# Transformer block: windowed attention, mLSTM, output projection and seven-product feed-forward

A Trainium2 kernel in Tile, and a series of changes to it. Each change is traced through the code, then its result is given.

The kernel normalises 2048 rows under a computed modulation, projects them, runs windowed attention beside an mLSTM, mixes both through `w_out`, and finishes with a feed-forward part built from seven block products. Products that need near-fp32 accuracy split each operand into high and low F32R parts, and `mm3` accumulates three matmuls in a PSUM bank; the tags `g`, `a`, `b`, `c`, `d` use all eight banks. Python generators in `fill` and `norms` interleave the phases: each `yield` marks a step that `pull` or `next` advances, which fixes the code order, and the PE follows that order under `manual_schedule`. Large results pass between phases through DRAM tiles such as `hop_d`, `og_d` and `x1_d`. Tile derives the semaphores and reuses a tag's slots once all accesses of the earlier tile are done.

## The inputs

The reference program's inputs, by name, type and shape:

~~~text
x: float32 [1, 2048, 1024]
c: float32 [1, 1024]
w_mod: float32 [1, 1024, 6144]
b_mod: float32 [1, 6144]
g_norm1: float32 [1, 1024]
w_in: float32 [1, 1024, 2832]
conv_w: float32 [1, 3, 1024]
conv_b: float32 [1, 1024]
b_gates: float32 [1, 16]
sink: float32 [1, 8]
g_attn_out: float32 [1, 512]
g_mlstm_out: float32 [1, 512]
w_out: float32 [1, 1024, 1024]
g_norm2: float32 [1, 1024]
w_ffn_in: float32 [1, 1024, 5632]
w_ffn_out: float32 [1, 2816, 1024]
g_final: float32 [1024]
~~~

## The kernel

This version passes the check below. Parts that the changes do not touch are left out, as marked.

~~~python
import math
from collections import deque
from contextlib import ExitStack
from itertools import chain, islice
import concourse.bass as bass
import concourse.tile as tile
from concourse import mybir
from concourse.masks import make_identity
from concourse._compat import with_exitstack
F32 = mybir.dt.float32
F32R = mybir.dt.float32r
BF16 = mybir.dt.bfloat16
I32 = mybir.dt.int32
AF = mybir.ActivationFunctionType
ALU = mybir.AluOpType
MUL, ADD, SUB, MAX, MIN = ALU.mult, ALU.add, ALU.subtract, ALU.max, ALU.min
PSUM = bass.MemoryType.PSUM
DRAM = bass.MemoryType.DRAM
P = 128
T = 2048
D = 1024
KT = D // P
NT = T // P
NB = T // 512
DFF = 2816
HA, KV, HD = 8, 2, 64
HM = 4
EPS = 1e-6
NEG = -1e30
C_QA, C_KA, C_VA, C_QM, C_KM, C_VM, C_OM, C_G = 0, 512, 640, 768, 1280, 1792, 2304, 2816
# ... lines 31 to 35 left out
):
# ... lines 37 to 41 left out
    cp = ctx.enter_context(tc.tile_pool(name="const", bufs=1))
    dp = ctx.enter_context(tc.tile_pool(name="dram", bufs=1, space=DRAM))
    pp = ctx.enter_context(tc.tile_pool(name="psum", bufs=2, space=PSUM))
    def bank(tag, name):
        return pp.tile([P, 512], F32, tag=tag, name=name, bufs={"g": 2, "a": 2, "b": 1, "c": 2, "d": 1}[tag])
    def mm3(o, lh, ll, rh, rl, first, last):
        pe.matmul(o, lh, rh, start=first, stop=False)
        pe.matmul(o, lh, rl, start=False, stop=False)
        pe.matmul(o, ll, rh, start=False, stop=last)
    vst_d = dp.tile([T, KV, 2, HD], F32, name="vst_d")
    vaug_d = dp.tile([T, HM, 129], F32, name="vaug_d")
    qk_d = dp.tile([2, HM, NB, P, 512], F32, name="qk_d")
    qst_d = dp.tile([HA, P, T], F32, name="qst_d")
    kst_d = dp.tile([KV, 2, P, T], F32, name="kst_d")
    mxa_d = dp.tile([NT, 512, P], F32, name="mxa_d")
    mxm_d = dp.tile([HM, NT, P, P], F32, name="mxm_d")
    og_d = dp.tile([NT, HM, P, P], F32, name="og_d")
    x1_d = dp.tile([T, D], F32, name="x1_d")
    st_d = dp.tile([2, P], F32, name="st_d")
    rw_d = dp.tile([3, P], F32, name="rw_d")
    bc_d = dp.tile([HM, NT, 4, P], F32, name="bc_d")
    gate_d = dp.tile([2, D], F32, name="gate_d")
    hop_d = dp.tile([2, 7, 4, P, 512], F32, name="hop_d")
    a_d = dp.tile([7, DFF // P // 2, P, 2, 512], F32, name="a_d")
    ident = cp.tile([P, P], F32, name="ident")
    make_identity(nc, ident)
    ones_r = cp.tile([P, P], F32R, name="ones_r")
    dve.memset(ones_r.bitcast(F32), 1.0)
    ones = ones_r.bitcast(F32)
    cols = cp.tile([P, 112], F32, name="cols")
    sc_col = cp.tile([P, KT], F32, name="sc_col")
    mod = cp.tile([P, 6, KT], F32, name="mod")
    gs1 = cp.tile([P, KT], F32, name="gs1")
    gs2 = cp.tile([P, KT], F32, name="gs2")
    cvw = cp.tile([P, 3, KT], F32, name="cvw")
    cvb = cp.tile([P, KT], F32, name="cvb")
    gml = cp.tile([P, HM], F32, name="gml")
    O_C, O_G1, O_G2, O_CB, O_CW, O_BM, O_GA, O_GM = 0, 8, 16, 24, 32, 56, 104, 108
    def rsqrt(pl, v, n, d, tag, bufs=2):
        vv, hh, yi, a = (pl.tile([P, n], dt, tag=tag + i, name=tag + i, bufs=bufs)
                         for i, dt in (("v", F32), ("h", F32), ("y", I32), ("a", F32)))
        y = yi.bitcast(F32)
        dve.tensor_scalar(vv, v, 1.0 / d, EPS, MUL, ADD)
        dve.tensor_scalar(yi, vv.bitcast(I32), -0.5, 1597463007.0, MUL, ADD)
        dve.tensor_scalar(hh, vv, -0.5, None, MUL)
        for _ in range(3):
            dve.tensor_tensor(a, y, y, MUL)
            dve.tensor_tensor(a, a, hh, MUL)
            dve.scalar_tensor_tensor(y, a, 1.5, y, ADD, MUL)
        return y
    fill = deque()
    def pull(n=1):
        while n > 0 and fill:
            if next(fill[0], None) is None:
                fill.popleft()
            else:
                n -= 1
    def finish_fill(g):
        while any(f is g for f in fill):
            pull()
    def split(src, hi, lo):
        act.activation(hi, src, AF.Copy)
        dve.tensor_tensor(lo, src, hi.bitcast(F32), SUB)
    xs, s2s = ExitStack(), ExitStack()
    hp = ctx.enter_context(tc.tile_pool(name="big", bufs=1, side="left"))
    def big(i, name, shape=(P, 2, 512), dt=F32R):
        return hp.tile(list(shape), dt, tag=f"big{i}", name=name)
    class Kt:
        def __init__(self, n, name):
            self.t = [[big(8 * n + 4 * z + i, name) for i in range(4)] for z in range(2)]
        def __call__(self, z, k, sl=slice(None)):
            return self.t[z][k // 2][:, k % 2, sl]
    hT = []
    def normalised(pl, xt, on_act=False):
        ssq = pl.tile([P, 4], F32, tag="ssq", name="ssq")
        for i in range(4):
            jk = pl.tile([P, D], BF16, tag="junk", name="junk", bufs=1)
            act.activation(jk, xt[i], AF.Square, accum_out=ssq[:, i:i + 1])
        r = rsqrt(pl, ssq, 4, D, "rs")
        for i in range(4):
            if on_act:
                act.activation(xt[i], xt[i], AF.Copy, scale=r[:, i:i + 1])
            else:
                dve.tensor_scalar(xt[i], xt[i], r[:, i:i + 1], None, MUL)
    def turned(t, xt, k, tag, gs, shift):
        ps = bank(tag, "trn")
        for i in range(4):
            pe.transpose(ps[:, i * P:(i + 1) * P], xt[i][:, k * P:(k + 1) * P], ident)
        act.activation(t, ps, AF.Identity, bias=shift[:, k:k + 1], scale=gs[:, k:k + 1])
    def norm_block(pl, xt, gs, shift, dst):
        normalised(pl, xt)
        for k in range(KT):
            t = pl.tile([P, 512], F32, tag="ntmp", name="ntmp", bufs=2)
            turned(t, xt, k, "bd"[k % 2], gs, shift)
            dve.tensor_copy(dst(0, k), t)
            dve.tensor_tensor(dst(1, k), t, dst(0, k).bitcast(F32), SUB)
            yield True
    wm_slots = deque(range(8, 16))
    def load_mod(m, z):
        r = []
        for k in range(0, KT, 2):
            w = big(wm_slots[0], "wmod", (P, 2, 512), F32)
            wm_slots.rotate(-1)
            sp.dma_start(w, w_mod[k * P:(k + 2) * P, m * D + z * 512:m * D + (z + 1) * 512]
                         .rearrange("(k p) c -> p k c", p=P))
            r.append(w)
        return r
    def mod_sum(pl, m, z, ws_, n_pe):
        acc = pl.tile([P, 512], F32, tag="macc", name="macc")
        for k in range(n_pe, KT):
            w = ws_[k // 2][:, k % 2, :]
            if k == n_pe:
                dve.tensor_scalar(acc, w, sc_col[:, k:k + 1], None, MUL)
            else:
                dve.scalar_tensor_tensor(acc, w, sc_col[:, k:k + 1], acc, MUL, ADD)
        if n_pe:
            ps = bank("b", "modrow")
            for k in range(n_pe):
                pe.matmul(ps[:1, :], sc_col[:, k:k + 1], ws_[k // 2][:, k % 2, :], start=k == 0, stop=False)
            pe.matmul(ps[:1, :], ones[:, 0:1], acc, start=False, stop=True)
            row = pl.tile([1, 512], F32, tag="mrow", name="mrow", bufs=1)
            act.activation(row, ps[:1, :], AF.Copy)
            ps = bank("b", "modps")
            for k in range(4):
                pe.matmul(ps[:, k:k + 1], row[:, k * P:(k + 1) * P], ones[:1, 0:1], start=True, stop=True)
        else:
            ps = bank("d", "modps")
            for k in range(4):
                pe.matmul(ps[:, k:k + 1], acc[:, k * P:(k + 1) * P], ones[:, 0:1], start=True, stop=True)
        mod_bias(m, z, ps)
    def mod_bias(m, z, ps):
        o = O_BM + m * KT + 4 * z
        dve.tensor_tensor(mod[:, m, 4 * z:4 * z + 4], ps[:, :4], cols[:, o:o + 4], ADD)
    wslots = deque()
    def load_w(src, shape, gate=None):
        pl, i = wslots[0]
        wslots.rotate(-1)
        r = pl.tile([P, D], F32, tag="wraw", name="wraw", bufs=1)
        hi = pl.tile([P, D], F32R, tag=f"w{i}h", name="whi", bufs=1)
        lo = pl.tile([P, D], F32R, tag=f"w{i}l", name="wlo", bufs=1)
# ... lines 182 to 188 left out
    def proj_cols(c0):
        return load_w(w_in[:, c0:c0 + P].rearrange("(k p) c -> p k c", p=P), (KT, P))
    maskb = cp.tile([P, 2, P], F32, name="maskb")
    s1 = xs.enter_context(tc.tile_pool(name="sx", bufs=2, side="left", reuse_waits="tile"))
    with tc.tile_pool(name="sw", bufs=2, side="right", reuse_waits="tile") as sw:
        c8 = s1.tile([8, P], F32, name="c8", bufs=1)
        rows = s1.tile([112, P], F32, name="rows", bufs=1)
# ... lines 196 to 202 left out
        cc8 = s1.tile([P, KT], F32, name="cc8", bufs=1)
        th = s1.tile([P, KT], F32, name="th", bufs=1)
# ... lines 205 to 215 left out
        pool.affine_select(maskb[:, 0, :], maskb[:, 0, :], pattern=[[1, P]], compare_op=ALU.is_ge,
                           fill=NEG, base=0, channel_multiplier=-1)
        pool.affine_select(maskb[:, 1, :], maskb[:, 1, :], pattern=[[-1, P]], compare_op=ALU.is_ge,
                           fill=NEG, base=0, channel_multiplier=1)
        bg = sw.tile([P, 16], F32, name="bg", bufs=1)
        sp.dma_start(bg, b_gates[0].partition_broadcast(P))
        def load_x(n):
            r = []
            for i in range(4):
                t = (big(20 + 4 * n + i, "xt", (P, D), F32) if n in (1, 2) else
                     s1.tile([P, D], F32, tag="x4", name="xt", bufs=4))
                sp.dma_start(t, x[(4 * n + i) * P:(4 * n + i + 1) * P, :])
                r.append(t)
            return r
        NA, NV = 272, 384
        wh = sw.tile([P, KT, NA + NV], F32R, name="wnh", bufs=1)
        wl = sw.tile([P, KT, NA + NV], F32R, name="wnl", bufs=1)
        BD = (slice(0, 4), slice(4, 8))
        def start_mod(z):
            for m in (1, 0):
                if (m, z) not in wm:
                    wm[m, z] = load_mod(m, z)
            for m, n_pe in ((1, 0), (0, 4)):
                mod_sum(s1, m, z, wm[m, z], n_pe)
            dve.scalar_tensor_tensor(gs1[:, BD[z]], mod[:, 1, BD[z]], 1.0, cols[:, O_G1 + 4 * z:O_G1 + 4 * z + 4], ADD, MUL)
        def load_nat(z):
            w4 = w_in[z * 512:(z + 1) * 512].rearrange("(k p) c -> p k c", p=P)
            r = [big(16 + 4 * z, "wnr", (P, 4, 144), F32)] + [big(17 + 4 * z + i, "wnr", (P, 2, 512), F32) for i in range(2)]
            sp.dma_start(r[0][:, :, 0:128], w4[:, :, C_VA:C_VA + 128])
            sp.dma_start(r[0][:, :, 128:144], w4[:, :, C_G:C_G + 16])
            for i in range(2):
                sp.dma_start(r[1 + i], w4[:, 2 * i:2 * i + 2, C_VM:C_VM + 512])
            return r
        def split_nat(z, r):
            ks = BD[z]
            act.activation(wh[:, ks, :144], r[0], AF.Copy)
            dve.tensor_tensor(wl[:, ks, :144], r[0], wh[:, ks, :144].bitcast(F32), SUB)
            for i in range(4):
                k, v = 4 * z + i, r[1 + i // 2][:, i % 2]
                act.activation(wh[:, k, 144:], v, AF.Copy)
                (pool, dve)[i % 2].tensor_tensor(wl[:, k, 144:], v, wh[:, k, 144:].bitcast(F32), SUB)
        def norm1(n, xt):
            hT.append(Kt(n, f"hT{n}"))
            return norm_block(s1, xt, gs1, mod[:, 0, :], hT[n])
        wrow = deque(["big24", "big25", "big26", "big27"])
        def mod_row(m):
            for z in range(2):
                acc = sw.tile([P, 512], F32, tag="macc", name="macc", bufs=1)
                for k in range(0, KT, 2):
                    w = (hp if "b" in wrow[0] else sw if "m" in wrow[0] else wp).tile([P, 2, 512], F32, tag=wrow[0], name="wmod", bufs=1)
# ... lines 266 to 273 left out
                hi = sw.tile([P, 512], F32R, tag="macch", name="macch", bufs=1)
                lo = sw.tile([P, 512], F32R, tag="maccl", name="maccl", bufs=1)
                split(acc, hi, lo)
                yield True
                ps = bank("c", "modrow")
                pe.matmul(ps, ones_r, hi, start=True, stop=False)
                pe.matmul(ps, ones_r, lo, start=False, stop=True)
                row = sw.tile([P, 512], F32, tag="macch", name="mrow", bufs=1)
                act.activation(row, ps, AF.Copy)
# ... lines 283 to 288 left out
        def nat_mm(n, i, pa, pv, ks):
            for o, cs in ((pa[:, :NA], slice(0, NA)), (pv[:, :NV], slice(NA, NA + NV))):
                for k in ks:
                    lh, ll = (hT[n](s, k, slice(i * P, (i + 1) * P)) for s in (0, 1))
                    mm3(o, lh, ll, wh[:, k, cs], wl[:, k, cs], k == 0, k == KT - 1)
        gn = cp.tile([P, 2, 2, HM, NT], F32, name="gn")
# ... lines 295 to 308 left out
        for n in range(NB):
# ... lines 310 to 313 left out
            if n + 2 == NB:
# ... lines 315 to 317 left out
                wp = ctx.enter_context(tc.tile_pool(name="w", bufs=1, side="left", reuse_waits="tile"))
# ... lines 319 to 322 left out
            for i in range(4):
                tt = 4 * n + i
                if n:
                    next(vecs, None)
                if n == 0 and i < 3:
                    pa, pv = ops[i]
                    nat_mm(n, i, pa, pv, range(4, KT))
# ... lines 330 to 332 left out
                vs = sw.tile([P, KV, 2, HD], F32R, tag="vs", name="vs", bufs=1)
                va = sw.tile([P, HM, 129], F32, tag="va", name="va")
                pav = pa[:, :128].rearrange("p (k d) -> p k d", k=KV)
                act.activation(vs[:, :, 0, :], pav, AF.Copy)
                dve.tensor_tensor(vs[:, :, 1, :], pav, vs[:, :, 0, :].bitcast(F32), SUB)
                dve.tensor_tensor(gn[:, :, :, :, tt], pa[:, 128:144].rearrange("p (d y h) -> p y d h", d=2, y=2), bgv, ADD)
                act.activation(va[:, 0, :128], pa[:, 144:272], AF.Copy)
                act.activation(va[:, 1:, :128], pv[:, :384].rearrange("p (h d) -> p h d", d=128), AF.Copy)
# ... lines 341 to 347 left out
    s2 = s2s.enter_context(tc.tile_pool(name="s2", bufs=2, side="right", reuse_waits="tile"))
    rT, wT, eT, dec = (s2.tile([P, P], F32, name=n, bufs=1) for n in ("rT", "wT", "eT", "dec"))
    def proj_mm(ps, w, n):
        for k in range(KT):
            for i in range(3):
                pe.matmul(ps, w[i == 2][:, k, :], hT[n](i == 1, k), start=(k == 0 and i == 0),
                          stop=(k == KT - 1 and i == 2))
                yield True
    def conv_tile(j, h, w=None):
# ... lines 357 to 359 left out
        edge = s2.tile([P, 2 * NB], F32, tag="edge", name="edge")
        prev = None
        def finish(a, n):
            t = s2.tile([P, 512], F32, tag="ctanh", name="ctanh")
            act.activation(t, a, AF.Tanh)
            dve.scalar_tensor_tensor(a, t, 1.0, a, ADD, MUL)
            sp.dma_start(qk_d[j, h, n], a)
        for n in range(NB):
            ps = bank("g", "gps")
            yield from proj_mm(ps, w, n)
            a = s2.tile([P, 512], F32, tag="cacc", name="cacc", bufs=3)
# ... lines 371 to 380 left out
    def qk_att(pl, tags, j):
        w = proj_cols(C_QA + j * P)
        for n in range(NB):
# ... lines 384 to 386 left out
            hi = pl.tile([P, 512], F32R, tag=tags[0][0], name="qhi", bufs=tags[0][1])
            lo = pl.tile([P, 512], F32R, tag=tags[1][0], name="qlo", bufs=tags[1][1])
# ... lines 389 to 400 left out
    def o_tiles(heads, blocks, ws_):
        if not ws_:
            ws_.extend(proj_cols(C_OM + h * P) for h in heads)
        for n in blocks:
            for h, w in zip(heads, ws_):
                ps = bank("g", "gps")
                yield from proj_mm(ps, w, n)
                t = wp.tile([P, 512], F32, tag="oth", name="oth")
                act.activation(t, ps, AF.Tanh, scale=0.5)
                sp.dma_start(og_d[4 * n:4 * n + 4, h].rearrange("c p t -> p c t"), t.rearrange("p (c t) -> p c t", c=4))
    later = []
    def tick():
        due = [f for k, f in later if k <= 0]
        later[:] = [[k - 1, f] for k, f in later if k > 0]
        for f in due:
            f()
    def mlstm(h, nb, nf):
        DS = float(128 ** -0.5)
        row = lambda d, cc: d * 64 + h * NT + cc
        cb = s2.tile([P, NT, 129], F32, tag="cb", name="cb", bufs=1)
        eTv = eT.rearrange("p (d r) -> p d r", d=2)
        def load_v(n):
            va = s2.tile([P, 4, 129], F32, tag="mv", name="mv", bufs=2)
            sp.dma_start(va, vaug_d[n * 512:(n + 1) * 512, h, :].rearrange("(c p) d -> p c d", p=P))
            return va
        def load_qk(j, n):
            t = s2.tile([P, 512], F32, tag="mqk", name="mqk", bufs=4)
            sp.dma_start(t, qk_d[j, h, n])
            return t
        def load_bc(cc):
            bc = s2.tile([P, 4, P], F32, tag="bc", name="bc", bufs=3)
            sp.dma_start(bc.rearrange("p j t -> p (j t)"), bc_d[h, cc].rearrange("j t -> (j t)").partition_broadcast(P))
            return bc
        def k_chunk(k_c, va_c, d, cc):
            tp = bank("a", "ktp")
            pe.transpose(tp[:, :P], k_c, ident)
            kn = s2.tile([P, P], F32, tag="kn", name="kn", bufs=3)
            act.activation(kn, tp[:, :P], AF.Copy)
            vw = s2.tile([P, 129], F32, tag="vw", name="vw", bufs=3)
            rr = row(d, cc)
            act.activation(vw, va_c, AF.Copy, scale=wT[:, rr:rr + 1])
            return kn, vw
        def kv_mm(kn, vw):
            kvp = bank("b", "kvp")
            pe.matmul(kvp[:, :129], kn, vw, start=True, stop=True)
            return kvp
# ... lines 447 to 471 left out
        def scores(cc):
# ... lines 473 to 480 left out
            ng = s2.tile([P, 2, P], F32, tag="ng", name="ng")
# ... lines 482 to 485 left out
            qs = s2.tile([P, 2, P], F32, tag="qs", name="qs")
# ... lines 487 to 489 left out
            sc = s2.tile([P, 2, P], F32, tag="sc", name="sc")
# ... lines 491 to 493 left out
        def products(cc, sc, qs, va_c, kv, cf):
            n, i = divmod(cc, 4)
            cn = None
            if kv:
                kvp = kv_mm(*kv)
                cn = s2.tile([P, 129], F32, tag="cf", name="cf")
# ... lines 500 to 512 left out
            if i == 0:
                out_[n] = (s2.tile([P, 4, P], F32, tag="hst", name="hst"), s2.tile([P, 4], F32, tag="mssq", name="mssq"))
            hst, ssq = out_[n]
            den = s2.tile([P, 2], F32, tag="den", name="den")
            rd = s2.tile([P, 2], F32, tag="rd", name="rd")
# ... lines 518 to 523 left out
            jk = s2.tile([P, P], BF16, tag="mjk", name="mjk", bufs=1)
# ... lines 525 to 530 left out
        def store(n, hst):
            tp = bank("a", "htp")
            for i in range(4):
                pe.transpose(tp[:, i * P:(i + 1) * P], hst[:, i, :], ident)
            og = s2.tile([P, 512], F32, tag="og", name="og", bufs=1)
            act.activation(og, tp, AF.Copy, scale=gml[:, h:h + 1])
            sp.dma_start(mxm_d[h, 4 * n:4 * n + 4].rearrange("c p t -> p c t"), og.rearrange("p (c t) -> p c t", c=4))
# ... lines 538 to 546 left out
    def att_loads(bi, kv):
        k0, k1 = max(0, bi - 1), min(NT - 1, bi + 1)
        nk = k1 - k0 + 1
        ks = slice(k0 * P, (k1 + 1) * P)
        q = s3.tile([P, 4, P], F32R, tag="aq", name="aq")
        sp.dma_start(q.bitcast(F32), qst_d[kv * 4:kv * 4 + 4, :, bi * P:(bi + 1) * P].rearrange("h p t -> p h t"))
        kk = s3.tile([P, 2, 3 * P], F32R, tag="ak", name="ak")
        sp.dma_start(kk[:, :, :nk * P].bitcast(F32), kst_d[kv, :, :, ks].rearrange("z p t -> p z t"))
        v = s3.tile([P, 3, P], F32R, tag="av", name="av", bufs=4)
        sp.dma_start(v[:, :nk, :].bitcast(F32), vst_d[ks, kv].rearrange("(n p) z d -> p n (z d)", p=P))
        return bi, kv, nk, (k0 - bi + 1) * P, q, kk, v
    class Unit:
        def __init__(self, bi, kv, nk, j0, q, kk, v):
            self.bi, self.kv, self.nk, self.j0, self.q, self.kk, self.v = bi, kv, nk, j0, q, kk, v
            self.NK = nk * P
            self.nmx = s3.tile([P, 4], F32, tag="nmx", name="nmx")
            self.rs = s3.tile([P, 4], F32, tag="ars", name="ars")
            self.p, self.pt = [], []
        def score(self, g):
# ... lines 566 to 569 left out
            p = s3.tile([P, 3 * P], F32, tag="ap", name="ap", bufs=8)
# ... lines 571 to 575 left out
        def normalize(self):
            dn = s3.tile([P, 4], F32, tag="adn", name="adn")
            dve.tensor_tensor(dn, self.nmx, skb[:, self.kv * 4:self.kv * 4 + 4], ADD)
            act.activation(dn, dn, AF.Exp)
            dve.tensor_tensor(dn, dn, self.rs, ADD)
            dve.reciprocal(dn, dn)
            for g in range(4):
                pool.tensor_scalar(self.p[g][:, :self.NK], self.p[g][:, :self.NK], dn[:, g:g + 1], 0.0, MUL, ADD)
        def transpose(self, i):
            if i >= self.nk:
                return
            tp = bank("ccb"[i], "atp")
            for g in range(4):
                pe.transpose(tp[:, g * P:(g + 1) * P], self.p[g][:, i * P:(i + 1) * P], ident)
            hi = s3.tile([P, 512], F32R, tag="apth", name="apth", bufs=3)
            lo = s3.tile([P, 512], F32R, tag="aptl", name="aptl", bufs=3)
            split(tp, hi, lo)
            self.pt.append((hi, lo))
        def values(self, i):
# ... lines 595 to 601 left out
            if i == self.nk - 1:
                t = s3.tile([64, 512], F32, tag="at", name="at")
# ... lines 604 to 611 left out
    t2 = s2.tile([P, 512], F32, tag="cacc", name="gt2", bufs=3)[:, :P]
    dve.memset(s2.tile([P, 512], F32, tag="ctanh", name="gt3")[:, 0:1], 0.0)
    gbig = s2.tile([P, NT, 129], F32, tag="cb", name="gates", bufs=1)
    free = iter(range(NT))
    def gt(name, w=1):
        t = gbig[:, next(free), :P]
        return t if w == 1 else t[:, :w]
# ... lines 619 to 644 left out
    sr = s2.tile([1, 2, P], F32, name="sr", bufs=1)
    sp.dma_start(sr, st_d.rearrange("(o j) r -> o j r", o=1))
    mn = s2.tile([1, P], F32, name="mn", bufs=1)
    rw = s2.tile([1, 3, P], F32, name="rw", bufs=1)
# ... lines 649 to 678 left out
    def gates_end():
        ps = bank("c", "gps2")
        for j, s in enumerate((r, wr, em)):
            pe.transpose(ps[:, j * P:(j + 1) * P], s, ident)
        for j, o in enumerate((rT, wT, eT)):
            dve.tensor_copy(o, ps[:, j * P:(j + 1) * P])
    hand = ExitStack()
    hand.enter_context(tc.manual_schedule(engines={mybir.EngineType.PE}))
    convs = [[conv_tile(j, h, w_first if h == 0 and j == 1 else None) for j in (1, 0)] for h in range(HM)]
    for h in range(HM):
        fill.extend(convs[h])
    pull(165)
    gates_end()
    tags2 = (("cacc", 3), ("ctanh", 2))
    first = [qk_att(s2, tags2, j) for j in (4, 0, 1, 2)]
    fill.extend(first)
    for h in range(HM):
        for g in convs[h]:
            finish_fill(g)
        pull(60)
        mlstm(h, 3, 8)
    for _ in range(6):
        tick()
        pull(4)
    for g in first:
        finish_fill(g)
    assert not fill and not later
    s2s.close()
    s3s, mxs = ExitStack(), ExitStack()
    s3 = s3s.enter_context(tc.tile_pool(name="s3", bufs=2, side="right", reuse_waits="tile"))
    bias = s3.tile([P, HA, 3 * P], BF16, name="abias", bufs=1)
    skb = s3.tile([P, HA], F32, name="skb", bufs=1)
    nsk = s3.tile([P, HA], F32, name="nsk", bufs=1)
    sp.dma_start(skb, sink[0].partition_broadcast(P))
    dve.tensor_scalar(nsk, skb, -1.0, None, MUL)
    dd = s3.tile([P, 3 * P], F32, tag="ap", name="dd", bufs=8)
    d2 = s3.tile([P, 3 * P], F32, tag="ap", name="d2", bufs=8)
    pool.iota(dd, pattern=[[1, 3 * P]], base=-P, channel_multiplier=-1, allow_small_or_imprecise_dtypes=True)
    dve.scalar_tensor_tensor(d2, dd, -1.0, dd, MUL, MAX)
    pool.affine_select(d2, d2, pattern=[[1, 3 * P]], compare_op=ALU.is_ge, fill=-NEG, base=0, channel_multiplier=-1)
    pool.affine_select(d2, d2, pattern=[[-1, 3 * P]], compare_op=ALU.is_ge, fill=-NEG, base=2 * P, channel_multiplier=1)
    for h in range(HA):
        dve.tensor_scalar(bias[:, h, :], d2, -(2.0 ** -(h + 1)), None, MUL)
    tags3 = (("qhi", 2), ("qlo", 2))
    second = [qk_att(s3, tags3, j) for j in (3,)]
    fill.extend(second)
    BO = tuple(reversed(range(NB)))
    TO = [4 * n + i for n in BO for i in range(4)]
    wo23 = []
    lasts = [o_tiles((2, 3), (n,), wo23) for n in BO]
    fill.extend([o_tiles((h,), range(NB), []) for h in (0, 1)] + lasts)
    order = [(bi, kv) for kv in range(KV) for bi in range(NT)]
    ahead = att_loads(*order[0])
    pull(44)
    u1 = u2 = None
    for s_ in range(len(order) + 2):
        if s_ + 1 == NT:
            for g in second:
                finish_fill(g)
        u0 = None
        if s_ < len(order):
            u0 = Unit(*ahead)
            if s_ + 1 < len(order):
                ahead = att_loads(*order[s_ + 1])
        for g in range(4):
            if u0:
                u0.score(g)
            pull(1)
            if u2 and g < 3:
                u2.values(g)
        if u0:
            u0.normalize()
        pull(1)
        for i in range(3):
            if u1:
                u1.transpose(i)
            pull(2 if i < 2 else 1)
        u2, u1 = u1, u0
    s3s.close()
    xp = ctx.enter_context(tc.tile_pool(name="xp", bufs=2, side="left", reuse_waits="tile"))
    mx = mxs.enter_context(tc.tile_pool(name="mx", bufs=2, side="right", reuse_waits="tile"))
    def mix_load(tt):
        raw = mx.tile([P, KT, P], F32, tag="mraw", name="mraw")
        sp.dma_start(raw[:, 0:4, :], mxa_d[tt].rearrange("(k p) t -> p k t", p=P))
        sp.dma_start(raw[:, 4:8, :], mxm_d[:, tt].rearrange("h p t -> p h t"))
        og = mx.tile([P, 4, P], F32, tag="og", name="og", bufs=1)
        sp.dma_start(og, og_d[tt].rearrange("h p t -> p h t"))
        xr = mx.tile([P, D], F32, tag="xr", name="xr")
        sp.dma_start(xr, x[tt * P:(tt + 1) * P, :])
        sq = mx.tile([P, 4, P], F32, tag="msq", name="msq", bufs=1)
        act.activation(sq, raw[:, 0:4, :], AF.Square)
        ss = mx.tile([P, P], F32, tag="mss", name="mss", bufs=1)
        dve.tensor_reduce(ss, sq.rearrange("p k t -> p t k"), axis=mybir.AxisListType.X, op=ADD)
        return tt, raw, og, xr, ss
    def mix_scale(tt, raw, og, xr, ss):
        ps = bank("b", "aps")
        pe.matmul(ps[:, :P], ones, ss, start=True, stop=True)
        r = rsqrt(mx, ps[:, :P], P, 512, "ar", 1)
        dve.scalar_tensor_tensor(raw[:, 4:8, :], og, 1.0, raw[:, 4:8, :], ADD, MUL)
        for k in range(4):
            dve.scalar_tensor_tensor(raw[:, k, :], raw[:, k, :], cols[:, O_GA + k:O_GA + k + 1], r, MUL, MUL)
        mh = mx.tile([P, KT, P], F32R, tag="mh", name="mh")
        ml = mx.tile([P, KT, P], F32R, tag="ml", name="ml")
        for ks in (slice(4, 8), slice(0, 4)):
            act.activation(mh[:, ks, :], raw[:, ks, :], AF.Copy)
        for e, ks in ((pool, slice(4, 8)), (dve, slice(0, 4))):
            e.tensor_tensor(ml[:, ks, :], raw[:, ks, :], mh[:, ks, :].bitcast(F32), SUB)
        return tt, xr, mh, ml
    wo = []
    def w_out_half(j):
        js = slice(j * 512, (j + 1) * 512)
        wo.append(Kt(3 - j, f"wo{j}"))
        for k in range(0, KT, 2):
            r = xp.tile([P, 2, 512], F32, tag="xt", name="wor", bufs=4)
            sp.dma_start(r, w_out[k * P:(k + 2) * P, js].rearrange("(k p) c -> p k c", p=P))
            hi, lo = (wo[j].t[z][k // 2] for z in range(2))
            pool.tensor_tensor(r, r, g1b[:, js].unsqueeze(1).to_broadcast([P, 2, 512]), MUL)
            act.activation(hi, r, AF.Copy)
            dve.tensor_tensor(lo, r, hi.bitcast(F32), SUB)
            pull(11)
    finish_fill(lasts[0])
    g1b = wp.tile([P, D], F32, tag="wraw", name="g1b", bufs=1)
    sp.dma_start(g1b, gate_d[0].partition_broadcast(P))
    mixes = deque([mix_load(TO[0])])
    pull(12)
    nxt = mix_scale(*mixes.popleft())
    mixes.append(mix_load(TO[1]))
    w_out_half(0)
    finish_fill(lasts[1])
    w_out_half(1)
    while fill:
        pull()
    OPS = ("B11", "B21", "T2", "T3", "T1", "T4", "B22")
    def norm2(hh, z, tags):
        n = BO[2 * hh + z]
        xt = [xp.tile([P, D], F32, tag="xt", name="x1t", bufs=4) for _ in range(4)]
        for i in range(4):
            sp.dma_start(xt[i], x1_d[(4 * n + i) * P:(4 * n + i + 1) * P, :])
        normalised(xp, xt, True)
        e = dve if hh else pool
        op = {o: hop_d[hh, i] for i, o in enumerate(OPS)}
        new = lambda: xp.tile([P, 512], F32, tag="n2", name="n2", bufs=5)
        for _ in range(4):
            yield True
        if z == 0:
            for k in range(KT):
                t = new()
                turned(t, xt, k, tags[k % 2], gs2, mod[:, 3, :])
                sp.dma_start(op["B11" if k < 4 else "B21"][k % 4], t)
                yield True
        else:
            for k in range(4):
                if hh == 0:
                    (b11, b21), (b12, b22) = ((w[:, 0, :], w[:, 1, :]) for w in (
                        wp.tile([P, 2, 512], F32, tag=f"w{i}{'hl'[k % 2]}", name="n2w", bufs=1) for i in range(2)))
                else:
                    b11, b21, b12, b22 = (new() for _ in range(4))
                t3 = new()
                sp.dma_start(b11, op["B11"][k])
                sp.dma_start(b21, op["B21"][k])
                turned(b12, xt, k, tags[0], gs2, mod[:, 3, :])
                yield True
                turned(b22, xt, k + 4, tags[1], gs2, mod[:, 3, :])
                sp.dma_start(op["B22"][k], b22)
                e.tensor_tensor(t3, b22, b12, SUB)
                sp.dma_start(op["T3"][k], t3)
                dve.tensor_tensor(b12, b12, b11, SUB)
                sp.dma_start(op["T1"][k], b12)
                dve.tensor_tensor(b11, b22, b12, SUB)
                sp.dma_start(op["T2"][k], b11)
                e.tensor_tensor(b21, b11, b21, SUB)
                sp.dma_start(op["T4"][k], b21)
                yield True
    def load_ops(hh, us):
        for u in us:
            hl = [[big(4 * u + 2 * z + i, OPS[u]) for i in range(2)] for z in range(2)]
            for i in range(2):
                hi, lo = hl[0][i], hl[1][i]
                sp.dma_start(lo.bitcast(F32), hop_d[hh, u, 2 * i:2 * i + 2].rearrange("k p t -> p k t"))
                act.activation(hi, lo.bitcast(F32), AF.Copy)
                (pool if hh and u in (3, 6) else dve).tensor_tensor(lo, lo.bitcast(F32), hi.bitcast(F32), SUB)
            yield hl
    def out_proj(tt, xr, mh, ml):
        for j in range(2):
            js = slice(j * 512, (j + 1) * 512)
            po = bank("ga"[j], "ops")
            for k in range(KT):
                mm3(po, mh[:, k, :], ml[:, k, :], wo[j](0, k), wo[j](1, k), k == 0, k == KT - 1)
                yield True
            dve.tensor_tensor(xr[:, js], xr[:, js], po, ADD)
        sp.dma_start(x1_d[tt * P:(tt + 1) * P, :], xr)
    ring = deque([("w", f"w{i}{z}") for i in range(2) for z in "hl"] + [("big", f"big{i}") for i in range(28, 32)]
                 + [("ff", f"r{i}") for i in range(4)])
    pools = {"w": wp, "big": hp}
    def ring_tile(name, shape=(P, 2, 512)):
        pl, tag = ring[0]
        ring.rotate(-1)
        return pools[pl].tile(list(shape), F32R, tag=tag, name=name, bufs=1)
    def load_raw(j, early=False):
        v = lambda t: t.rearrange("p (k c) -> p k c", c=P)
        g = wp.tile([P, D], F32, tag="wraw", name="graw", bufs=1)
        a21 = wp.tile([P, 512], F32, tag="oth", name="A21", bufs=1)
        a22 = (xp.tile([P, 512], F32, tag="junk", name="A22r", bufs=1) if early else
               pools["ff"].tile([P, 512], F32, tag="tm", name="A22r", bufs=1))
# ... lines 883 to 887 left out
    def weights(raw, early=False):
        w11, w12, s2_, s3_, s1_, w22, s4_ = (ring_tile(n) for n in ("A11", "A12", "S2", "S3", "S1", "A22", "S4"))
        g, a21, a22 = raw
        a11, a12 = g[:, :512], g[:, 512:]
        def part(t, f, e):
            act.activation(t[:, 0, :], f, AF.Copy)
            e.tensor_tensor(t[:, 1, :], f, t[:, 0, :].bitcast(F32), SUB)
        def comb(f, g, op):
            t = (xp.tile([P, 512], F32, tag="n2", name="sf", bufs=5) if early else
                 pools["ff"].tile([P, 512], F32, tag="sf", name="sf", bufs=2))
            pool.tensor_tensor(t, f, g, op)
            return t
# ... lines 900 to 910 left out
        return w11, w12, s2_, s3_, s1_, w22, s4_
    norms = deque()
    hop = []
    for tt in range(NT):
        fill.append(out_proj(*nxt))
        if tt in (5, 9):
            norms.append(norm2(0, (tt - 5) // 4, "cd"))
        if tt == NT - 1:
            assert not norms
            hop.extend(load_ops(0, range(4)))
            nxt_w = weights(load_raw(0, True), True)
        for i in range(16):
            pull(1)
            if i == 0 and mixes:
                nxt = mix_scale(*mixes.popleft())
            if i == 2 and tt + 2 < NT:
                mixes.append(mix_load(TO[tt + 2]))
            if norms and i % 4 == 1 and next(norms[0], None) is None:
                norms.popleft()
        while fill:
            pull()
    hop.extend(load_ops(0, range(4, 7)))
    hand.close()
    mxs.close()
    with tc.tile_pool(name="ff", bufs=1, side="right", reuse_waits="tile") as ff:
        NJ = DFF // P
        KH = NJ // 2
        def ot(name, shape=(P, 512), dt=F32):
            return ff.tile(list(shape), dt, tag="ot", name=name, bufs=7)
        banks = deque("gaca")
        AOP = {o: i for i, o in enumerate(("A11", "A12", "S4", "A22", "S1", "S2", "S3"))}
        kept = {}
        def pair(hh, j, ws_, hop, after=lambda u: None):
            def prod(u):
                ps = bank(banks[0], "fp")
                banks.rotate(-1)
                w, (hi, lo) = ws_[u], hop[u]
                for k in range(4):
                    ks = slice(k * P, (k + 1) * P)
                    mm3(ps, w[:, 0, ks], w[:, 1, ks], hi[k // 2][:, k % 2, :], lo[k // 2][:, k % 2, :], k == 0, k == 3)
                return ps
            def store(o, t):
                sp.dma_start(a_d[AOP[o], j % KH, :, hh, :], t)
# ... lines 954 to 968 left out
            if half == 0:
                kept[0], kept[1] = (ff.tile([P, 512], F32, tag=f"ka{i}", name=f"ka{i}", bufs=1) for i in range(2))
# ... lines 971 to 995 left out
        HOPS = {3: 1, 4: 1, 5: 1, 6: 4}
        JO = [m * KH + j for j in range(KH) for m in range(2)]
        raw = load_raw(JO[1])
        for hh in range(2):
            for i, j in enumerate(JO):
                ws_ = nxt_w
                if hh == 0 or i + 1 < NJ:
                    nxt_w = weights(raw)
                    if hh == 0 or i + 2 < NJ:
                        raw = load_raw(JO[(i + 2) % NJ])
                else:
                    break
# ... lines 1008 to 1013 left out
                for _ in range(2):
                    if hh == 0 and i > 0 and norms and next(norms[0], None) is None:
                        norms.popleft()
            assert not norms
        aring = deque([("ff", f"r{i}") for i in range(4)] + [("w", f"w{i}{z}") for i in range(2) for z in "hl"])
        wring = deque([("xp", "xt")] * 4)
        def from_ring(rg, name, shape):
            pl, tag = rg[0]
            rg.rotate(-1)
            return pools[pl].tile(list(shape), F32R, tag=tag, name=name, bufs=4 if tag == "xt" else 1)
        def load_a(u, k):
            ah, al = (from_ring(aring, n, (P, D)) for n in ("ah", "al"))
            sp.dma_start(al.bitcast(F32), a_d[AOP[u], k].rearrange("p h t -> p (h t)"))
            act.activation(ah, al.bitcast(F32), AF.Copy)
            dve.tensor_tensor(al, al.bitcast(F32), ah.bitcast(F32), SUB)
            return ah, al
        def split_w(f):
            w = from_ring(wring, "w2", (P, 2, 512))
            act.activation(w[:, 0, :], f, AF.Copy)
            dve.tensor_tensor(w[:, 1, :], f, w[:, 0, :].bitcast(F32), SUB)
            return w
        W2 = [{}, {}, {}]
        W11, W12, W22 = range(3)
        def load_w2(b, k):
            if b < 2:
                if k < 2:
                    t = xp.tile([P, 512], F32, tag="n2", name="w2n", bufs=5)
# ... lines 1041 to 1044 left out
            elif k == NJ // 2 - 1:
                t = wp.tile([P, 512], F32, tag="oth", name="w2o", bufs=1)
# ... lines 1047 to 1054 left out
        def load_w21(k):
            sp.dma_start(W2[1][k], w_ffn_out[(k + KH) * P:(k + KH + 1) * P, 0:512])
# ... lines 1057 to 1078 left out
        def operands(u, k):
            if u == "A11":
                load_w2(W11, k)
            if u == "S2":
                load_w2(W22, k)
            a = load_a(u, k)
            w = op_w(u, k)
            if u == "A11" :
                load_w2(W12, k)
            return a, w
        early = [operands("A11", k) for k in range(2)]
        pair(1, JO[-1], nxt_w, hop)
        g2h = wp.tile([P, D], F32, tag="wraw", name="g2h", bufs=1)
        sp.dma_start(g2h, gate_d[1].partition_broadcast(P))
        pool.tensor_scalar(g2h, g2h, 0.5, None, MUL)
        deps = xp.tile([P, 1], F32, name="deps", bufs=1)
        dve.memset(deps, D * EPS)
        gfb = [ff.tile([P, 512], F32, tag="sf", name="gfb", bufs=2) for _ in range(2)]
        for m in range(2):
            sp.dma_start(gfb[m], g_final[m * 512:(m + 1) * 512].partition_broadcast(P))
        M = (slice(0, 512), slice(512, 1024))
        ra, rb = [], []
        def x1_row(tt, slot):
            t = big(slot, "x1r", (P, D), F32)
            sp.dma_start(t, x1_d[tt * P:(tt + 1) * P, :])
            return t
        def root(v0, v1):
            vv, hh, yi, a = (xp.tile([P, 1], dt, tag="fr" + i, name="fr" + i, bufs=2)
# ... lines 1107 to 1115 left out
        def square(z, m, o):
            jk = xp.tile([P, D], BF16, tag="junk", name="junk", bufs=1)
            act.activation(jk[:, M[m]], z[:, M[m]], AF.Square, accum_out=o)
        def row1(i):
# ... lines 1120 to 1124 left out
            ssq = xp.tile([P, 2], F32, tag="fssq", name="fssq")
            jk = xp.tile([P, D], BF16, tag="junk", name="junk", bufs=1)
# ... lines 1127 to 1131 left out
        sq0 = [xp.tile([P, 2], F32, tag="fssq0", name="fssq0", bufs=8) for _ in range(8)]
        def row0(i):
            xr = x1_row(TO[8 * (i // 4) + i % 4], i % 2)
            z = ra[i]
            pool.tensor_tensor(z, z, g2h, MUL)
            dve.tensor_tensor(z, z, xr, ADD)
        def row0_half(i, m, ps):
            z = ra[i][:, M[m]]
            dve.tensor_tensor(z, z, ps, ADD)
            square(ra[i], m, sq0[i][:, m:m + 1])
# ... lines 1142 to 1168 left out
        for u in ("A11", "S2", "S3", "S1", "A22", "A12", "S4"):
            KL = 7 if u == "S4" else 2
# ... lines 1171 to 1173 left out
            def mms(i, k, a, w):
                is_ = slice(i * P, (i + 1) * P)
                mm3(ps[i], a[0][:, is_], a[1][:, is_], w[:, 0, :], w[:, 1, :], k == 0, k == KH - 1)
# ... lines 1177 to 1192 left out
_INS = ['x', 'c', 'w_mod', 'b_mod', 'g_norm1', 'w_in', 'conv_w', 'conv_b', 'b_gates', 'sink',
        'g_attn_out', 'g_mlstm_out', 'w_out', 'g_norm2', 'w_ffn_in', 'w_ffn_out', 'g_final']
_OUTS = [((1, 2048, 1024), 'float32')]
def kernel(**inputs):
# ... lines 1197 to 1203 left out
    for name in _INS:
        a = _np.ascontiguousarray(inputs[name])
        arrays[f"in_{name}_dram"] = a
        args.append(nc.dram_tensor(f"in_{name}_dram", a.shape, _mybir.dt.from_np(a.dtype), kind="ExternalInput").ap())
    for i, (shape, dtype) in enumerate(_OUTS):
        dt = _mybir.dt.from_np(_np.dtype(dtype))
        args.append(nc.dram_tensor(f"out_{i}_dram", shape, dt, kind="ExternalOutput").ap())
# ... lines 1211 to 1216 left out
~~~

## The check

Each version is built for the chip and then run in the instruction-level simulator with its race detector on. The run must end, and the outputs must be finite and agree with the reference within bounds. A version can fail by a data race (a PSUM bank conflict among them), a semaphore race, a deadlock, NaN or inf, wrong values, a read of memory that it has not written, or a refusal by the build. The simulator fills memory that was never written with NaN and refuses most reads of bytes that still belong to an earlier tile. Tile gives a tile its slot at its first write; tiles of one tag take their slots in the order in which the code first writes them, while other ready work may be reordered; a deadlock over slots is found when the kernel is built.

## Change 1, to the kernel above

~~~diff
--- before.py
+++ after.py
@@ -129,7 +129,7 @@
             pe.transpose(ps[:, i * P:(i + 1) * P], xt[i][:, k * P:(k + 1) * P], ident)
         act.activation(t, ps, AF.Identity, bias=shift[:, k:k + 1], scale=gs[:, k:k + 1])
     def norm_block(pl, xt, gs, shift, dst):
-        normalised(pl, xt)
+        normalised(pl, xt, len(hT) == 1)
         for k in range(KT):
             t = pl.tile([P, 512], F32, tag="ntmp", name="ntmp", bufs=2)
             turned(t, xt, k, "bd"[k % 2], gs, shift)
@@ -235,7 +235,7 @@
             for m in (1, 0):
                 if (m, z) not in wm:
                     wm[m, z] = load_mod(m, z)
-            for m, n_pe in ((1, 0), (0, 4)):
+            for m, n_pe in ((1, 0), (0, 0)):
                 mod_sum(s1, m, z, wm[m, z], n_pe)
             dve.scalar_tensor_tensor(gs1[:, BD[z]], mod[:, 1, BD[z]], 1.0, cols[:, O_G1 + 4 * z:O_G1 + 4 * z + 4], ADD, MUL)
         def load_nat(z):
@@ -763,14 +763,16 @@
         sp.dma_start(raw[:, 4:8, :], mxm_d[:, tt].rearrange("h p t -> p h t"))
         og = mx.tile([P, 4, P], F32, tag="og", name="og", bufs=1)
         sp.dma_start(og, og_d[tt].rearrange("h p t -> p h t"))
-        xr = mx.tile([P, D], F32, tag="xr", name="xr")
-        sp.dma_start(xr, x[tt * P:(tt + 1) * P, :])
         sq = mx.tile([P, 4, P], F32, tag="msq", name="msq", bufs=1)
         act.activation(sq, raw[:, 0:4, :], AF.Square)
         ss = mx.tile([P, P], F32, tag="mss", name="mss", bufs=1)
         dve.tensor_reduce(ss, sq.rearrange("p k t -> p t k"), axis=mybir.AxisListType.X, op=ADD)
-        return tt, raw, og, xr, ss
-    def mix_scale(tt, raw, og, xr, ss):
+        return tt, raw, og, ss
+    def load_xr(tt):
+        xr = mx.tile([P, D], F32, tag="xr", name="xr")
+        sp.dma_start(xr, x[tt * P:(tt + 1) * P, :])
+        return xr
+    def mix_scale(tt, raw, og, ss):
         ps = bank("b", "aps")
         pe.matmul(ps[:, :P], ones, ss, start=True, stop=True)
         r = rsqrt(mx, ps[:, :P], P, 512, "ar", 1)
@@ -783,7 +785,7 @@
             act.activation(mh[:, ks, :], raw[:, ks, :], AF.Copy)
         for e, ks in ((pool, slice(4, 8)), (dve, slice(0, 4))):
             e.tensor_tensor(ml[:, ks, :], raw[:, ks, :], mh[:, ks, :].bitcast(F32), SUB)
-        return tt, xr, mh, ml
+        return tt, mh, ml
     wo = []
     def w_out_half(j):
         js = slice(j * 512, (j + 1) * 512)
@@ -800,7 +802,7 @@
     g1b = wp.tile([P, D], F32, tag="wraw", name="g1b", bufs=1)
     sp.dma_start(g1b, gate_d[0].partition_broadcast(P))
     mixes = deque([mix_load(TO[0])])
-    pull(12)
+    pull(20)
     nxt = mix_scale(*mixes.popleft())
     mixes.append(mix_load(TO[1]))
     w_out_half(0)
@@ -839,16 +841,15 @@
                 turned(b12, xt, k, tags[0], gs2, mod[:, 3, :])
                 yield True
                 turned(b22, xt, k + 4, tags[1], gs2, mod[:, 3, :])
-                sp.dma_start(op["B22"][k], b22)
                 e.tensor_tensor(t3, b22, b12, SUB)
-                sp.dma_start(op["T3"][k], t3)
                 dve.tensor_tensor(b12, b12, b11, SUB)
-                sp.dma_start(op["T1"][k], b12)
                 dve.tensor_tensor(b11, b22, b12, SUB)
-                sp.dma_start(op["T2"][k], b11)
                 e.tensor_tensor(b21, b11, b21, SUB)
-                sp.dma_start(op["T4"][k], b21)
+                done = (("B22", b22), ("T3", t3), ("T1", b12), ("T2", b11), ("T4", b21))
                 yield True
+            yield True
+            for o, t in done:
+                sp.dma_start(op[o][3], t)
     def load_ops(hh, us):
         for u in us:
             hl = [[big(4 * u + 2 * z + i, OPS[u]) for i in range(2)] for z in range(2)]
@@ -858,7 +859,7 @@
                 act.activation(hi, lo.bitcast(F32), AF.Copy)
                 (pool if hh and u in (3, 6) else dve).tensor_tensor(lo, lo.bitcast(F32), hi.bitcast(F32), SUB)
             yield hl
-    def out_proj(tt, xr, mh, ml):
+    def out_proj(tt, mh, ml, xr):
         for j in range(2):
             js = slice(j * 512, (j + 1) * 512)
             po = bank("ga"[j], "ops")
@@ -911,8 +912,9 @@
         return w11, w12, s2_, s3_, s1_, w22, s4_
     norms = deque()
     hop = []
+    xr = load_xr(TO[0])
     for tt in range(NT):
-        fill.append(out_proj(*nxt))
+        fill.append(out_proj(*nxt, xr))
         if tt in (5, 9):
             norms.append(norm2(0, (tt - 5) // 4, "cd"))
         if tt == NT - 1:
@@ -925,6 +927,8 @@
                 nxt = mix_scale(*mixes.popleft())
             if i == 2 and tt + 2 < NT:
                 mixes.append(mix_load(TO[tt + 2]))
+            if i == 9 and tt + 1 < NT:
+                xr = load_xr(TO[tt + 1])
             if norms and i % 4 == 1 and next(norms[0], None) is None:
                 norms.popleft()
         while fill:
~~~

The change uses ACT scaling in one first-norm block, sets `n_pe` to 0 in `start_mod`, splits `load_xr` out of `mix_load`, pulls 20 steps before the first `mix_scale`, and moves `norm2`'s five operand stores behind its `k` loop. Two things are to be checked: whether each `out_proj` receives the `xr` of its own row tile, and whether every `hop_d` slice that `load_ops` reads has been stored.

`xr = load_xr(TO[0])` stands before the `tt` loop, and `fill.append(out_proj(*nxt, xr))` binds the tile when the generator is created. Within trip `tt`, `nxt` becomes the scaled mix of `TO[tt + 1]` at `i == 0`, and `xr` becomes `load_xr(TO[tt + 1])` at `i == 9`. The next append therefore joins a mix and a row load of one tile. The first place holds.

In the `else` branch of `norm2`, each of the four trips assigns a fresh tuple to `done`, and no line inside the loop stores `B22`, `T3`, `T1`, `T2` or `T4`. After the loop only the fourth tuple remains, and it goes to `op[o][3]`. Slices 0, 1 and 2 of these five operands have no writer; only `B11` and `B21`, stored by the `z == 0` branch, are complete.

At `tt == NT - 1`, `load_ops(0, range(4))` reaches `u` = 2, which is `"T2"`. Its load with `i` = 0 takes `2 * i:2 * i + 2`, slices 0 and 1. All of it is memory never written, so the load reads NaN.

Verdict: it produces NaN or inf.

Result: the version produced NaN or inf.

~~~text
NonfiniteError: hop_d_76 has 131072 nan elements, 100%
~~~

## Change 2, to the kernel above

~~~diff
--- before.py
+++ after.py
@@ -129,7 +129,7 @@
             pe.transpose(ps[:, i * P:(i + 1) * P], xt[i][:, k * P:(k + 1) * P], ident)
         act.activation(t, ps, AF.Identity, bias=shift[:, k:k + 1], scale=gs[:, k:k + 1])
     def norm_block(pl, xt, gs, shift, dst):
-        normalised(pl, xt)
+        normalised(pl, xt, len(hT) == 1)
         for k in range(KT):
             t = pl.tile([P, 512], F32, tag="ntmp", name="ntmp", bufs=2)
             turned(t, xt, k, "bd"[k % 2], gs, shift)
@@ -235,7 +235,7 @@
             for m in (1, 0):
                 if (m, z) not in wm:
                     wm[m, z] = load_mod(m, z)
-            for m, n_pe in ((1, 0), (0, 4)):
+            for m, n_pe in ((1, 0), (0, 0)):
                 mod_sum(s1, m, z, wm[m, z], n_pe)
             dve.scalar_tensor_tensor(gs1[:, BD[z]], mod[:, 1, BD[z]], 1.0, cols[:, O_G1 + 4 * z:O_G1 + 4 * z + 4], ADD, MUL)
         def load_nat(z):
@@ -763,14 +763,16 @@
         sp.dma_start(raw[:, 4:8, :], mxm_d[:, tt].rearrange("h p t -> p h t"))
         og = mx.tile([P, 4, P], F32, tag="og", name="og", bufs=1)
         sp.dma_start(og, og_d[tt].rearrange("h p t -> p h t"))
-        xr = mx.tile([P, D], F32, tag="xr", name="xr")
-        sp.dma_start(xr, x[tt * P:(tt + 1) * P, :])
         sq = mx.tile([P, 4, P], F32, tag="msq", name="msq", bufs=1)
         act.activation(sq, raw[:, 0:4, :], AF.Square)
         ss = mx.tile([P, P], F32, tag="mss", name="mss", bufs=1)
         dve.tensor_reduce(ss, sq.rearrange("p k t -> p t k"), axis=mybir.AxisListType.X, op=ADD)
-        return tt, raw, og, xr, ss
-    def mix_scale(tt, raw, og, xr, ss):
+        return tt, raw, og, ss
+    def load_xr(tt):
+        xr = mx.tile([P, D], F32, tag="xr", name="xr")
+        sp.dma_start(xr, x[tt * P:(tt + 1) * P, :])
+        return xr
+    def mix_scale(tt, raw, og, ss):
         ps = bank("b", "aps")
         pe.matmul(ps[:, :P], ones, ss, start=True, stop=True)
         r = rsqrt(mx, ps[:, :P], P, 512, "ar", 1)
@@ -783,7 +785,7 @@
             act.activation(mh[:, ks, :], raw[:, ks, :], AF.Copy)
         for e, ks in ((pool, slice(4, 8)), (dve, slice(0, 4))):
             e.tensor_tensor(ml[:, ks, :], raw[:, ks, :], mh[:, ks, :].bitcast(F32), SUB)
-        return tt, xr, mh, ml
+        return tt, mh, ml
     wo = []
     def w_out_half(j):
         js = slice(j * 512, (j + 1) * 512)
@@ -800,7 +802,7 @@
     g1b = wp.tile([P, D], F32, tag="wraw", name="g1b", bufs=1)
     sp.dma_start(g1b, gate_d[0].partition_broadcast(P))
     mixes = deque([mix_load(TO[0])])
-    pull(12)
+    pull(20)
     nxt = mix_scale(*mixes.popleft())
     mixes.append(mix_load(TO[1]))
     w_out_half(0)
@@ -827,6 +829,7 @@
                 sp.dma_start(op["B11" if k < 4 else "B21"][k % 4], t)
                 yield True
         else:
+            done = ()
             for k in range(4):
                 if hh == 0:
                     (b11, b21), (b12, b22) = ((w[:, 0, :], w[:, 1, :]) for w in (
@@ -834,21 +837,22 @@
                 else:
                     b11, b21, b12, b22 = (new() for _ in range(4))
                 t3 = new()
+                for o, t in done:
+                    sp.dma_start(op[o][k - 1], t)
                 sp.dma_start(b11, op["B11"][k])
                 sp.dma_start(b21, op["B21"][k])
                 turned(b12, xt, k, tags[0], gs2, mod[:, 3, :])
                 yield True
                 turned(b22, xt, k + 4, tags[1], gs2, mod[:, 3, :])
-                sp.dma_start(op["B22"][k], b22)
                 e.tensor_tensor(t3, b22, b12, SUB)
-                sp.dma_start(op["T3"][k], t3)
                 dve.tensor_tensor(b12, b12, b11, SUB)
-                sp.dma_start(op["T1"][k], b12)
                 dve.tensor_tensor(b11, b22, b12, SUB)
-                sp.dma_start(op["T2"][k], b11)
                 e.tensor_tensor(b21, b11, b21, SUB)
-                sp.dma_start(op["T4"][k], b21)
+                done = (("B22", b22), ("T3", t3), ("T1", b12), ("T2", b11), ("T4", b21))
                 yield True
+            yield True
+            for o, t in done:
+                sp.dma_start(op[o][3], t)
     def load_ops(hh, us):
         for u in us:
             hl = [[big(4 * u + 2 * z + i, OPS[u]) for i in range(2)] for z in range(2)]
@@ -858,7 +862,7 @@
                 act.activation(hi, lo.bitcast(F32), AF.Copy)
                 (pool if hh and u in (3, 6) else dve).tensor_tensor(lo, lo.bitcast(F32), hi.bitcast(F32), SUB)
             yield hl
-    def out_proj(tt, xr, mh, ml):
+    def out_proj(tt, mh, ml, xr):
         for j in range(2):
             js = slice(j * 512, (j + 1) * 512)
             po = bank("ga"[j], "ops")
@@ -911,8 +915,9 @@
         return w11, w12, s2_, s3_, s1_, w22, s4_
     norms = deque()
     hop = []
+    xr = load_xr(TO[0])
     for tt in range(NT):
-        fill.append(out_proj(*nxt))
+        fill.append(out_proj(*nxt, xr))
         if tt in (5, 9):
             norms.append(norm2(0, (tt - 5) // 4, "cd"))
         if tt == NT - 1:
@@ -925,6 +930,8 @@
                 nxt = mix_scale(*mixes.popleft())
             if i == 2 and tt + 2 < NT:
                 mixes.append(mix_load(TO[tt + 2]))
+            if i == 9 and tt + 1 < NT:
+                xr = load_xr(TO[tt + 1])
             if norms and i % 4 == 1 and next(norms[0], None) is None:
                 norms.popleft()
         while fill:
~~~

The change defers `norm2`'s five operand stores by one `k` step through `done`, splits `load_xr` out of `mix_load`, and adjusts the first norm, `start_mod` and one `pull` count. Two things are to be checked: whether each tile in `done` is stored to its own `hop_d` slice before its slot's next tile is first written, and whether each `out_proj` receives the `xr` of its own row tile.

In trip `k` the loop `for o, t in done:` stands after the `tile()` calls and before `sp.dma_start(b11, op["B11"][k])`, the trip's first write. Slots are taken at first writes, so the calls claim nothing. With `hh` 0 the pair tiles alternate between the `h` and `l` tags; with `hh` 1 a trip's five `n2` tiles fill all five slots. Either way the previous trip's tiles are stored, in code order, before their slots' next first write, and Tile holds that write for those stores.

Trip 0 finds `done = ()`. Trips 1 to 3 store to `op[o][k - 1]`, indices 0 to 2, and the last loop stores to index 3, so five operands receive all four slices. Nothing modifies a tile after it enters `done`. The extra `yield` brings `norm2(0, 1)` to 14 advances; it joins at `tt` 9, and four advances a trip exhaust it in trip 12, ahead of `assert not norms` at `tt` 15.

`out_proj(*nxt, xr)` receives its arguments at the call. In trip `tt`, `mix_scale` yields `TO[tt + 1]` at `i == 0` and `load_xr(TO[tt + 1])` rebinds `xr` at `i == 9`; before trip 0 both belong to `TO[0]`. Each call pairs one row tile.

Verdict: it passes the check.

Result: the version passed the check.

## Change 3, on top of change 2

~~~diff
--- before.py
+++ after.py
@@ -129,7 +129,7 @@
             pe.transpose(ps[:, i * P:(i + 1) * P], xt[i][:, k * P:(k + 1) * P], ident)
         act.activation(t, ps, AF.Identity, bias=shift[:, k:k + 1], scale=gs[:, k:k + 1])
     def norm_block(pl, xt, gs, shift, dst):
-        normalised(pl, xt, len(hT) == 1)
+        normalised(pl, xt)
         for k in range(KT):
             t = pl.tile([P, 512], F32, tag="ntmp", name="ntmp", bufs=2)
             turned(t, xt, k, "bd"[k % 2], gs, shift)
@@ -235,7 +235,7 @@
             for m in (1, 0):
                 if (m, z) not in wm:
                     wm[m, z] = load_mod(m, z)
-            for m, n_pe in ((1, 0), (0, 0)):
+            for m, n_pe in ((1, 0), (0, 4)):
                 mod_sum(s1, m, z, wm[m, z], n_pe)
             dve.scalar_tensor_tensor(gs1[:, BD[z]], mod[:, 1, BD[z]], 1.0, cols[:, O_G1 + 4 * z:O_G1 + 4 * z + 4], ADD, MUL)
         def load_nat(z):
@@ -763,6 +763,8 @@
         sp.dma_start(raw[:, 4:8, :], mxm_d[:, tt].rearrange("h p t -> p h t"))
         og = mx.tile([P, 4, P], F32, tag="og", name="og", bufs=1)
         sp.dma_start(og, og_d[tt].rearrange("h p t -> p h t"))
+        xr = mx.tile([P, D], F32, tag="xr", name="xr")
+        sp.dma_start(xr, x[tt * P:(tt + 1) * P, :])
         sq = mx.tile([P, 4, P], F32, tag="msq", name="msq", bufs=1)
         act.activation(sq, raw[:, 0:4, :], AF.Square)
         ss = mx.tile([P, P], F32, tag="mss", name="mss", bufs=1)
~~~

The change restores DVE scaling in the first norm and `n_pe` of 4 in `start_mod`, and makes `mix_load` again load an `xr` tile, which it does not return, beside `load_xr`. Two things are to be checked: whether the two slots of tag `xr` serve the tiles of both functions in first-write order without a deadlock, and whether `out_proj` adds into the `xr` that `load_xr` filled for its row tile.

Pool `mx` gives tag `xr` two slots. A tile from `mix_load` has one access, its load, so its slot frees when that DMA completes. A tile from `load_xr` lives until its `out_proj` stores `x1_d`, and `while fill:` emits that store before trip `tt` ends. First writes run: `TO[0]` and `TO[1]` from `mix_load`, `TO[0]` from `load_xr`, then one `mix_load` at `i == 2` of trips 0 to 13 and one `load_xr` at `i == 9` of trips 0 to 14.

At `i == 2` the only tile with accesses still to come in the code is the current `out_proj` row, so the other slot can serve the `mix_load` tile and, once that load completes, the `load_xr` tile. The current `out_proj` needs no later `xr` tile, so its release waits on nothing behind it and no circle forms.

Inside `mix_load`, `xr` is a local name, and the return is `tt, raw, og, ss`. The `xr` in `fill.append(out_proj(*nxt, xr))` is set only by `load_xr(TO[0])` and `load_xr(TO[tt + 1])`, matching `nxt`, so `out_proj` adds into the filled row.

Verdict: it passes the check.

Result: the version passed the check.
